# A change to a kernel

A Trainium2 kernel in raw Bass. Each change is traced through the code before it is run; then its result is given, and at the end why.

## The inputs

From the reference program:

~~~python
D_MODEL = 2048
BATCH = 1
SEQ = 256
DEPTH = 1
GRID_W = 64
CTX_LEN = 256
EPS = 1e-6
MLA_HEADS = 8
MLA_NOPE = 128
MLA_ROPE = 64
MLA_V = 128
MLA_Q_RANK = 512
MLA_KV_RANK = 512
MLA_SCALE = (MLA_NOPE + MLA_ROPE) ** -0.5
ROPE_BASE = 10000.0
NA_HEADS = 4
NA_HEAD_DIM = 128
NA_KH = 8
NA_KW = 16
NA_SCALE = NA_HEAD_DIM ** -0.5
FN_GROUPS = 4
FN_CH = 128
MLA_WIDTH = MLA_HEADS * MLA_V
NA_WIDTH = NA_HEADS * NA_HEAD_DIM
FN_WIDTH = FN_GROUPS * FN_CH
MIX_WIDTH = MLA_WIDTH + NA_WIDTH + FN_WIDTH
IN_SPLITS = (MLA_Q_RANK, MLA_KV_RANK, MLA_ROPE, NA_WIDTH, NA_WIDTH, NA_WIDTH, FN_WIDTH)
IN_COLS = sum(IN_SPLITS)
D_FF = 5632
CONV_W = 3
Q_BLOCK = 128
HEAD_DIM = 64
A_Q_HEADS = 16
A_KV_HEADS = 4
A_GROUP = A_Q_HEADS // A_KV_HEADS
WINDOW = 128
B_HEADS = 16
BLOCK = 128
D_FF_2 = ((8 * D_MODEL // 3 + 255) // 256) * 256
A_Q_W = A_Q_HEADS * HEAD_DIM
A_KV_W = A_KV_HEADS * HEAD_DIM
B_W = B_HEADS * HEAD_DIM
IN_WIDTH = sum(IN_SPLITS_2)
_drawn_inputs = setup_inputs
def setup_inputs(seed=0):
    out = dict(first_inputs(seed))
    for name, value in second_inputs(seed + 1).items():
        if name != "x":
            out[name + "_2"] = value
    return out
def setup_inputs(seed=0):
    import zlib
    import numpy as np
    out = dict(_drawn_inputs(seed))
    spreads = {}
    factors = {'g_attn': 7.577,
     'g_ffn': 3.292,
     'g_q': 8.0,
     'g_kv': 8.0,
     'na_rpb': 8.0,
     'conv_b': 4.058,
     'norm_mix_g_2': 5.144,
     'sink_logits_2': 17.777,
     'norm_ffn_g_2': 4.065,
     'norm_final_g_2': 7.653}
    for name, (base, spread) in spreads.items():
        noise = np.random.default_rng([zlib.crc32(name.encode()), seed]).standard_normal(out[name].shape)
        drawn = base * np.exp(spread * noise) if base else spread * noise
        out[name] = __import__('jax').numpy.asarray(drawn.astype(out[name].dtype))
    for name, factor in factors.items():
        out[name] = (out[name] * factor).astype(out[name].dtype)
    return out
~~~

## The kernel

This version passes the check below. Parts that the changes do not touch are left out, as marked.

~~~python
from contextlib import ExitStack
import numpy as np
import concourse.bass as bass
from concourse import mybir
F32 = mybir.dt.float32
F32R = mybir.dt.float32r
ALU = mybir.AluOpType
ACT = mybir.ActivationFunctionType
AX_X = mybir.AxisListType.X
P = 128
D = 2048
T = 256
KT = D // P
FF = 5632
FT = FF // P
R = 4
LEAD = R
CH = 1024
GW = 512
CPG = KT // 2
EPS = 1e-6
BIG = 1e30
MLA_H, NOPE, ROPE, VD, RANK = 8, 128, 64, 128, 512
RT = RANK // P
MLA_SCALE = (NOPE + ROPE) ** -0.5
NA_H, NA_ROWS, GRID_W, NA_KH, NA_KW = 4, 4, 64, 8, 16
NA_SCALE = 128 ** -0.5
FN_G = 4
HEADS = MLA_H + NA_H
# ... lines 30 to 47 left out
BASE = {}
N_CHUNKS = 0
for _s, _g, _n in STAGES:
    BASE[_s] = N_CHUNKS
    N_CHUNKS += _g * _n
N_EXTRA = 4 * D // GW * CPG
EXTRA = {}
# ... lines 55 to 58 left out
for _i in range(len(_pace) + 4):
    if _i >= 10 and _left:
        _spare += _pace[_i - 6] - 1
        _n = min(int(_spare), 3, _left)
        if _n:
            EXTRA[BASE["cq"] + _i] = _n
            _spare -= _n
            _left -= _n
# ... lines 67 to 85 stand in the diff
               ("out", 16), ("up", 88), ("down", 16), ("qa", 8), ("kva", 2), ("qkb", 16),
               ("gates", 32), ("bra", 16), ("brb", 16), ("out2", 16), ("up2", 88), ("down2", 16)):
    SUMS[_s] = N_SUMS
    N_SUMS += _n
# ... lines 90 to 96 left out
for _i, (_s, _n) in enumerate((("x", KT), ("ctx", KT), ("ckv", RT), ("cq", RT),
                               ("ffn", KT), ("fin", KT), ("mix2", KT), ("ffn2", KT), ("fin2", KT))):
    NORM[_s] = (_t, 0, _i, _n)
    _t += 0 if _s == "fin" else _n
def plus(base, it, per):
    return base if it is None else it * per + base
def host_tables():
# ... lines 104 to 132 left out
    col = np.arange(GRID_W)[None, :]
# ... lines 134 to 142 left out
def two_blocks(nc, xT, ctxT, vecs_d, w_mod, w_in, w_uq, w_ukv, rpb, w_fnet, w_out, w_up, w_down,
# ... lines 144 to 146 left out
    with ctx:
        def sem(name):
            return ctx.enter_context(nc.semaphore(name))
        top = [-(-nc.sbuf_base // 32) * 32]
        def place(name, shape, dt=F32, at=None):
            size = 4 * int(np.prod(shape[1:]))
            if at is None:
                at = top[0]
                top[0] += -(-size // 32) * 32
            assert at + size <= nc.sbuf_usable_end, (name, at + size - nc.sbuf_usable_end)
            return nc.alloc_sbuf_tensor_at(name, shape, dt, offset=at), at
        raw, _ = place("raw", [P, R, CH])
        hi, _ = place("hi", [P, R, CH], F32R)
        lo, _ = place("lo", [P, R, CH], F32R)
        x, _ = place("x", [P, KT, T])
        pair, _ = place("pair", [P, KT, 2, T], F32R)
        tmp, tmp_at = place("tmp", [P, 4, T])
        base, _ = place("base", [P, 2 * P + 2])
        ident, ones, pick = base[:, 0:P], base[:, P:2 * P], base[0:4, 2 * P:2 * P + 2]
        vecs, _ = place("vecs", [P, NV])
        mod, _ = place("mod", [P, 2, 6 * KT])
        csil, _ = place("csil", [P, KT, 2])
        csplit, _ = place("csplit", [P, KT, 4], F32R)
        gain, _ = place("gain", [P, 3, KT])
        std, _ = place("std", [P, T])
        rinv, _ = place("rinv", [P, 2, T])
        small, _ = place("small", [P, 8 * 24])
        rope, rope_at = place("rope", [P, 2 * T + P])
        cos, sin, rot = rope[:, 0:T], rope[:, T:2 * T], rope[:, 2 * T:2 * T + P]
        reg = top[0]
        K1 = 1024
        ctxpair, _ = place("ctxpair", [P, KT, 2, T], F32R, reg)
        cq, _ = place("cq", [P, RT, T], at=reg + 32 * K1)
        mrows, _ = place("mrows", [P, 2, GW], at=reg + 32 * K1)
        ckv, _ = place("ckv", [P, RT, 2, T], at=reg + 36 * K1)
        cqn, _ = place("cqn", [P, RT, 2, T], F32R, reg + 44 * K1)
        ckvn, _ = place("ckvn", [P, 2, RT, 2, T], F32R, reg + 52 * K1)
        kre, _ = place("kre", [P, 2, T], at=reg + 68 * K1)
        kro, _ = place("kro", [P, 2, T], at=reg + 70 * K1)
        qn, _ = place("qn", [P, NA_H, T], at=reg + 72 * K1)
        kn, _ = place("kn", [P, NA_H, 2, T], at=reg + 76 * K1)
        vn, _ = place("vn", [P, 4, GW], at=reg + 84 * K1)
        f_sb, _ = place("f_sb", [P, 2, GW], at=reg + 92 * K1)
        ctx_x, _ = place("ctx_x", [P, KT, T], at=reg + 76 * K1)
        dft, _ = place("dft", [P, 4 * T + 2 * P], at=reg)
        wfn, _ = place("wfn", [P, FN_G, P], at=reg + 5 * K1)
        uv, _ = place("uv", [P, FN_G, 2 * T], at=reg + 7 * K1)
        spec, _ = place("spec", [P, FN_G, T], at=reg + 15 * K1)
        knope, _ = place("knope", [P, MLA_H, 2, T], at=reg)
        v_sb, _ = place("v_sb", [P, 4, MLA_H * VD], at=reg + 16 * K1)
        qnope, _ = place("qnope", [P, MLA_H, T], at=reg + 32 * K1)
        qrope, _ = place("qrope", [P, MLA_H // 2, T], at=reg + 40 * K1)
        prob, _ = place("prob", [P, 2, 2, 2 * T], at=reg + 44 * K1)
        probT, _ = place("probT", [P, 2, 4, T], at=reg + 52 * K1)
        bias, _ = place("bias", [P, NA_H, 2, T], at=reg + 60 * K1)
        late, _ = place("late", [P, 4, GW], at=reg + 80 * K1)
        hid, _ = place("hid", [P, FT, 2, T], F32R, reg)
        sq_acc, _ = place("sq_acc", [P, 2, 2, T], at=reg + 88 * K1)
        sq_slot, _ = place("sq_slot", [P, 2, 2, T], at=reg + 92 * K1)
        gate, _ = place("gate", [P, 4, T], at=reg + 88 * K1)
        val, _ = place("val", [P, 4, T], at=reg + 92 * K1)
        qa, _ = place("qa", [P, PAIRS, T], at=reg)
        ka, _ = place("ka", [P, 2, T], at=reg + 8 * K1)
        va, _ = place("va", [P, 2, A_KV * HD], at=reg + 10 * K1)
        qkb, _ = place("qkb", [P, 2 * PAIRS, T], at=reg + 12 * K1)
        vb, _ = place("vb", [P, 2, B_H * HD], at=reg + 28 * K1)
        gates, _ = place("gates", [P, 2 * KT, T], at=reg + 36 * K1)
        W3 = 3 * P
        sa, _ = place("sa", [P, 2, 2, W3], at=reg + 68 * K1)
        saT, _ = place("saT", [P, 2, 2, W3], at=reg + 74 * K1)
        sp_, _ = place("sp_", [P, 2, 2, W3], at=reg + 80 * K1)
        zb, _ = place("zb", [P, 3, 2, W3], at=reg + 86 * K1)
        lnb, _ = place("lnb", [P, 2, W3], at=tmp_at)
        dist, _ = place("dist", [P, 2 * P], at=tmp_at + 3 * K1)
        stick, _ = place("stick", [P, 4 * P], at=rope_at)
        pair2, _ = place("pair2", [P, KT, 2, T], F32R, reg)
        ps = ctx.enter_context(nc.psum_tensor("ps", [P, 8, 512], F32))
        def vec(name, i=0, n=1, it=None, per=0):
            o = VEC[name][0] + i
            if it is None:
                return vecs[:, o:o + n]
            return vecs[:, bass.ds(it * per + o, n)]
        landed = [sem(f"landed{i}") for i in range(R)]
        s_x, s_ctx, s_vecs, s_tabs = sem("x_landed"), sem("ctx_landed"), sem("vecs_landed"), sem("tabs_landed")
# ... lines 231 to 236 stand in the diff
        sq_ready, sq_used, std_ready, rinv_ready = sem("sq_ready"), sem("sq_used"), sem("std_ready"), sem("rinv_ready")
        scaled, norm_hi, norm_lo = sem("scaled"), sem("norm_hi"), sem("norm_lo")
        zeroed = sem("zeroed")
        turned, rope_mul, roped = sem("turned"), sem("rope_mul"), sem("roped")
        uv_done, uv_copied, spec_done, spec_copied, fn_done = (sem("uv_done"), sem("uv_copied"), sem("spec_done"),
                                                              sem("spec_copied"), sem("fn_done"))
        o_hi, o_lo = sem("o_hi"), sem("o_lo")
        scores, biased, maxed, negmax = sem("scores"), sem("biased"), sem("maxed"), sem("negmax")
        exps, recips, probs = sem("exps"), sem("recips"), sem("probs")
        flipped, flips_copied, mixed = sem("flipped"), sem("flips_copied"), sem("mixed")
        bias_masked = sem("bias_masked")
        resid = sem("resid")
        centre, sides, silu_done, prod = sem("centre"), sem("sides"), sem("silu_done"), sem("prod")
        hid_hi, hid_lo = sem("hid_hi"), sem("hid_lo")
        tmp_read, qb_scaled, gated, merged = (sem("tmp_read"), sem("qb_scaled"),
                                                         sem("gated"), sem("merged"))
        m_hi, m_lo = sem("m_hi"), sem("m_lo")
        sw_scores, sw_biased, sw_max, sw_neg = sem("sw_scores"), sem("sw_biased"), sem("sw_max"), sem("sw_neg")
        sw_exps, sw_sum, sw_probs, sw_flip, sw_flipc = (sem("sw_exps"), sem("sw_sum"), sem("sw_probs"),
                                                       sem("sw_flip"), sem("sw_flipc"))
        sb_z, sb_zb, sb_ln, sb_sp, sb_suffix, sb_d, sb_a = (sem("sb_z"), sem("sb_zb"), sem("sb_ln"), sem("sb_sp"),
                                                           sem("sb_suffix"), sem("sb_d"), sem("sb_a"))
        sb_step = sem("sb_step")
        sq_piece, sq_added, sq_sum, mix_ms, x_between = (sem("sq_piece"), sem("sq_added"), sem("sq_sum"), sem("mix_ms"),
                                                         sem("x_between"))
# ... lines 262 to 267 stand in the diff
            prev = p - R
            if prev >= len(SEQ):
                e.wait_ge(lo_ready, plus(prev - N_EXTRA + 1, it, per))
            elif prev >= 0:
                kind, i = SEQ[prev]
# ... lines 273 to 279 stand in the diff
        def split_view(part, c, k, n):
            return part[:, c % R, 0:k * n].rearrange("p (k n) -> p k n", k=k)
        def pieces(c, *parts):
            r = raw[:, slot(c), :]
            ds = [p[:, c % R, :] for p in parts]
            if BASE["kr"] <= c < BASE["kr"] + 2:
                src = r[:, 0:CH // 2].rearrange("p (k n) -> p k n", n=ROPE)
                ds = [d.rearrange("p (k j n) -> p k j n", j=2, n=ROPE) for d in ds]
                return [[d[:, :, j] for d in ds] + [src] for j in range(2)]
            if BASE["uq"] <= c < BASE["ukv"]:
                n = 2 * 2 * (NOPE + ROPE)
                src = r[:, 0:n].rearrange("p (k m n) -> p k m n", k=2, m=2)
                ds = [d[:, 0:n].rearrange("p (k n) -> p k n", k=2) for d in ds]
                plain = [d[:, :, 0:2 * NOPE].rearrange("p k (m n) -> p k m n", m=2) for d in ds]
                rotary = [d[:, :, 2 * NOPE:].rearrange("p k (m n) -> p k m n", m=2) for d in ds]
                return [plain + [src[:, :, :, 0:NOPE]], rotary + [src[:, :, :, NOPE:]]]
            if BASE["qa"] <= c < BASE["kva"]:
                return [[d[:, k * GW:(k + 1) * GW].rearrange("p (i a d) -> p i a d", i=4, a=2) for d in ds]
                        + [r[:, k * GW:(k + 1) * GW].rearrange("p (a i d) -> p i a d", i=4, a=2)] for k in range(2)]
# ... lines 299 to 305 stand in the diff
                    m = e.activation(h, r, ACT.Copy)
                m.then_inc(hi_ready, 1)
        def split_lo(e, a, b, it=None, per=0):
            for c in range(a, min(b, N_CHUNKS)):
                e.wait_ge(hi_ready, plus(c + 1, it, per))
                for l, h, r in pieces(c, lo, hi):
                    m = e.tensor_tensor(l, r, h.bitcast(F32), ALU.subtract)
# ... lines 313 to 337 stand in the diff
            e.wait_ge(extra_used, 2 * CPG * b)
            for i in range(a, b):
                for m in range(4):
                    col = 4 * (i - a) + m
                    r = e.matmul(ps[:, bank, col:col + 1], late_acc(i)[:, m * P:(m + 1) * P], ones[:, 0:1],
                                 start=True, stop=True)
            r.then_inc(mod_sum, 1)
        def late_bias(e, n, a, b, bank):
            e.wait_ge(mod_sum, n)
            o = 2 * KT + 4 * a
            k = 4 * (b - a)
            e.tensor_tensor(mod[:, 0, o:o + k], ps[:, bank, 0:k], vec("b_mod", o, k), ALU.add).then_inc(late_mod, 1)
        def group(e, c0, n_chunks, kpc, w, jobs, it=None, per=0, need=None):
            for ch in range(n_chunks):
                c = c0 + ch
                e.wait_ge(lo_ready, plus(c + 1, it, per))
                for k in range(kpc):
                    kt = ch * kpc + k
                    if need is not None:
                        need(kt)
                    last = jobs(kt, split_view(hi, c, kpc, w)[:, k], split_view(lo, c, kpc, w)[:, k],
                                kt == 0, kt == n_chunks * kpc - 1)
                last.then_inc(weights_used, 1)
# ... lines 361 to 371 left out
            e.matmul(out, ahi, wlo, start=False, stop=False)
            return e.matmul(out, ahi, whi, start=False, stop=last)
        @block.sync
# ... lines 375 to 386 stand in the diff
                load(e, c, raw_view(c, 2, GW), wm[:, 2 * ch:2 * ch + 2, col:col + GW])
                if c == 6:
                    e.dma_start(x[:], xT.rearrange("(t p) n -> p t n", p=P)).then_inc(s_x, 16)
                if c == 22:
                    e.dma_start(ctx_x[:], ctxT.rearrange("(t p) n -> p t n", p=P)).then_inc(s_ctx, 16)
            def stream(w, stage, col, g=0, it=None, per=0, col_per=0, kts=2, n=GW, chunks=CPG):
                wv = w.rearrange("(t p) n -> p t n", p=P)
                for ch in range(chunks):
# ... lines 395 to 401 stand in the diff
                    stream(w_in, stage, col, kts=8, n=ROPE, chunks=2)
                else:
                    stream(w_in, stage, col)
            for g in range(4):
                stream(w_uq, "uq", g * 384, g, n=384, chunks=2)
            for g in range(4):
                stream(w_ukv, "ukv", g * GW, g, chunks=2)
# ... lines 409 to 417 stand in the diff
            ffn_stream(w_up, w_down, "up", "down")
            for g in range(2):
                stream(w_in2, "qa", g * GW, g)
            stream(w_in2, "kva", 1024)
            with e.Fori(0, 2) as j:
# ... lines 423 to 443 left out
        def _(e):
# ... lines 445 to 453 left out
            for r in range(NA_ROWS):
                a0 = NA_KH - 1 - r
                src = rpb[:, :, a0:a0 + NA_ROWS, :].rearrange("w h a c -> w h (a c)")
                e.dma_start(bias[(r % 2) * GRID_W:(r % 2 + 1) * GRID_W, :, r // 2, :], src).then_inc(s_bias, 16)
# ... lines 458 to 485 left out
        def square(e, n, src, scale=None):
# ... lines 487 to 490 left out
            else:
                e.activation(sq_slot[:, n % 2, 0], src[:, 0], ACT.Square, scale=scale[:, 0:1])
                e.activation(sq_slot[:, n % 2, 1], src[:, 1], ACT.Square, scale=scale[:, 1:2]).then_inc(sq_piece, 1)
        def add_square(e, n, acc, first, apart=1):
# ... lines 495 to 512 left out
        def inv_rms(e, name, slot=0):
# ... lines 514 to 517 left out
        def norm_scale(e, name, t, src, g, slot=0, out=None):
# ... lines 519 to 560 left out
        SH1, SC1, GT1, SH2, SC2, GT2 = (KT * i for i in range(6))
        def modv(which, off, t, n=1):
# ... lines 563 to 576 left out
        def _(e):
# ... lines 578 to 612 left out
            e.wait_ge(sums_ready, SUMS["ckv"] + 8)
# ... lines 614 to 618 left out
            e.activation(rinv[:].rearrange("p s t -> p (s t)"), ps[:, STAT["ckv"], :], ACT.Sqrt, bias=vec("eps"),
                         scale=1.0 / RANK).then_inc(std_ready, 1)
# ... lines 621 to 641 left out
            for g in range(FN_G):
                e.wait_ge(fn_done, g + 1)
                e.activation(pair[:, HEADS + g, 0, :], ps[:, 4 + g, 0:T], ACT.Copy).then_inc(o_hi, 1)
# ... lines 645 to 650 left out
            for i in range(HEADS + 2):
# ... lines 652 to 660 left out
                if i < HEADS:
                    for t in range(2):
# ... lines 663 to 667 left out
                        e.activation(prob[:, i % 2, t, :], src, ACT.Exp, bias=small[:, 24 + n:25 + n],
                                     scale=MLA_SCALE if i < MLA_H else 1.0,
# ... lines 670 to 677 left out
                    e.wait_ge(resid, RES["out"] + 4 * g + 2 * i + 2)
                    square(e, SQ["ffn"] + 2 * g + i, x[:, 4 * g + 2 * i:4 * g + 2 * i + 2, :])
            root(e, "ffn")
# ... lines 681 to 699 stand in the diff
                            e.activation(gate[:, m, :], tmp[:, m, :], ACT.Silu).then_inc(silu_done, 1)
                    for m in range(4):
# ... lines 702 to 715 stand in the diff
                    square(e, n + 2 * g + i, x[:, 4 * g + 2 * i:4 * g + 2 * i + 2, :])
            def down_splits(stage, norm):
                at = BASE[stage] + LEAD + CPG
                end = BASE[stage] + 4 * (FT // 2) + LEAD
                for g in range(4):
                    e_g = BASE[stage] + (g + 1) * (FT // 2) + LEAD
# ... lines 722 to 727 left out
                    for i in range(2):
                        e.wait_ge(resid, RES[stage] + 4 * g + 2 * i + 2)
# ... lines 730 to 736 left out
            e.activation(std[:], rinv[:, 1, :], ACT.Sqrt, bias=vec("eps")).then_inc(std_ready, 1)
            norm_hi_part(e, "mix2", SRC["mix2"][2])
            for g in range(2):
                for m in range(4):
                    e.wait_ge(sums_ready, SUMS["qa"] + 4 * g + m + 1)
                    e.activation(qa[:, 4 * g + m, :], tmp[:, m, :], ACT.Copy, scale=HD ** -0.5).then_inc(tmp_read, 1)
# ... lines 743 to 753 left out
            e.wait_ge(sums_ready, SUMS["qkb"] + 16)
            e.activation(qkb[:, 0:PAIRS, :], qkb[:, 0:PAIRS, :], ACT.Copy, scale=HD ** -0.5).then_inc(qb_scaled, 1)
# ... lines 756 to 762 left out
            with e.Fori(0, 4) as j:
                for g in range(2):
                    split_hi(e, b + g * CPG, b + (g + 1) * CPG, j, 2 * CPG)
                    for m in range(4):
                        e.wait_ge(sums_ready, plus(SUMS["gates"] + 4 * g + m + 1, j, 8))
                        e.activation(gates[:, bass.ds(j * 8 + 4 * g + m, 1), :].rearrange("p a t -> p (a t)"),
                                     tmp[:, m, :], ACT.Sigmoid).then_inc(tmp_read, 1)
            e.wait_ge(tmp_read, 8 + 2 * KT)
            e.dma_start(dist[:], dist_tab).then_inc(s_dist, 16)
            for i in range(PAIRS + 2):
                if i < PAIRS:
# ... lines 774 to 778 left out
                    e.activation(lnb[:], lnb[:], ACT.Exp, scale=-1.0).then_inc(sb_step, 1)
                    e.wait_ge(sb_step, 2 * i + 2)
                    e.activation(lnb[:], lnb[:], ACT.Ln, bias=1.0).then_inc(sb_ln, 1)
# ... lines 782 to 789 left out
                if i < PAIRS:
# ... lines 791 to 793 left out
                    for h in range(2):
                        for b_ in range(2):
                            q = slice(0, P) if b_ == 0 else slice(P, W3)
                            k = 2 * h + b_
                            e.activation(sa[:, i % 2, h, q], sa[:, i % 2, h, q], ACT.Exp,
                                         bias=small[:, 136 + k:137 + k],
# ... lines 800 to 826 left out
        def _(e):
# ... lines 828 to 941 left out
            for g in range(4):
# ... lines 943 to 945 left out
                e.tensor_tensor(tmp[:, g % 2, :], ps[:, g, 0:T], sin, ALU.mult).then_inc(rope_mul, 1)
                e.tensor_tensor(qrope[:, g, :], qrope[:, g, :], cos, ALU.mult).then_inc(roped, 1)
                e.wait_ge(rope_mul, 3 + g)
                e.wait_ge(roped, 5 + 2 * g)
                e.tensor_tensor(qrope[:, g, :], qrope[:, g, :], tmp[:, g % 2, :], ALU.add).then_inc(roped, 1)
# ... lines 951 to 963 left out
            for i in range(HEADS + 2):
                if i == 1:
                    e.wait_ge(s_bias, 16 * NA_ROWS)
                    e.wait_ge(s_dft, 48)
                    for h in range(NA_H):
                        v = bias[:, h].rearrange("p t (a c) -> p (t a) c", c=GRID_W)
                        mk = tmp[:, 3, 0:GRID_W].unsqueeze(1).to_broadcast([P, 2 * NA_ROWS, GRID_W])
                        e.tensor_tensor(v, v, mk, ALU.add).then_inc(bias_masked, 1)
                if i < HEADS:
                    for t in range(2):
                        n = 2 * i + t
                        e.wait_ge(scores, n + 1)
                        if i >= MLA_H:
# ... lines 977 to 983 left out
                            e.tensor_scalar(pb[:, T:2 * T], bk[:, T:2 * T], NA_SCALE, None, ALU.mult).then_inc(biased, 1)
# ... lines 985 to 990 left out
                        e.tensor_scalar(small[:, 24 + n:25 + n], small[:, n:n + 1],
                                        -(MLA_SCALE if i < MLA_H else 1.0), None, ALU.mult).then_inc(negmax, 1)
# ... lines 993 to 997 left out
                if i < HEADS:
                    for t in range(2):
                        n = 2 * i + t
                        e.wait_ge(exps, n + 1)
                        e.reciprocal(small[:, 72 + n:73 + n], small[:, 48 + n:49 + n]).then_inc(recips, 1)
# ... lines 1003 to 1016 stand in the diff
                    if it is None:
                        xt = x[:, t, :]
                        gv = None if gt is None else modv(0, gt, t)
                    else:
                        xt = x[:, bass.ds(it * per_t + t, 1), :].rearrange("p a t -> p (a t)")
                        gv = None if gt is None else mod[:, 0, bass.ds(it * per_t + gt + t, 1)]
                    e.wait_ge(sums_ready, plus(SUMS[stage] + t + 1, it, per_t))
                    e.scalar_tensor_tensor(out=xt, in0=tmp[:, m, :], scalar=1.0 if gv is None else gv, in1=xt,
                                           op0=ALU.mult, op1=ALU.add).then_inc(resid, 1)
            def onto_x(at, stage, size, gt, end, squared):
                b = BASE[stage]
                for g in range(4):
# ... lines 1029 to 1033 left out
                    for m in range(4):
                        if g:
                            e.wait_ge(resid, RES[stage] + 4 * (g - 1) + m + 1)
# ... lines 1037 to 1041 left out
                    residual(stage, g, gt, tiles=[3])
                    squared(g)
                return at
            def squared(name):
                def add(g):
                    for i in range(2):
# ... lines 1048 to 1082 stand in the diff
                    for m in range(4):
                        sum_out(m, tmp[:, m, :])
                        if conv and m:
                            taps(0, gate, m - 1)
                        c = b + LEAD + CPG + 2 * m
# ... lines 1088 to 1098 stand in the diff
                        if m == 3:
                            hidden_low(0)
                        c = b + LEAD + 2 * CPG + 2 * m
                        split_lo(e, c, c + 2, j, 2 * CPG)
# ... lines 1103 to 1108 stand in the diff
                    add_square(e, SQ["fin"] + 4 * g + i, sq_acc[:, i % 2], g == 0 and i < 2, 2)
            ffn("up", "down", 0, True, GT2, squared_twice)
            inv_rms(e, "fin")
            e.tensor_tensor(rinv[:, 1, :], rinv[:, 0, :], rinv[:, 0, :], ALU.mult).then_inc(mix_ms, 1)
            e.wait_ge(mix_ms, 1)
            e.wait_ge(sq_sum, 6)
            e.scalar_tensor_tensor(out=rinv[:, 1, :], in0=ps[:, STAT["mix2"], 0:T], scalar=1.0 / D, in1=rinv[:, 1, :],
                                   op0=ALU.mult, op1=ALU.mult).then_inc(mix_ms, 1)
            def block1_out(t):
                e.scalar_tensor_tensor(out=x[:, t, :], in0=x[:, t, :], scalar=vec("g_final", t), in1=rinv[:, 0, :],
                                       op0=ALU.mult, op1=ALU.mult).then_inc(x_between, 1)
# ... lines 1120 to 1148 left out
            with e.Fori(0, 2) as j:
                for g in range(2):
                    split_lo(e, b + LEAD + g * CPG, b + LEAD + (g + 1) * CPG, j, 2 * CPG)
                    e.wait_ge(weights_used, plus(b + (g + 1) * CPG, j, 2 * CPG))
# ... lines 1153 to 1158 left out
            with e.Fori(0, 4) as j:
                for g in range(2):
                    split_lo(e, b + LEAD + g * CPG, b + LEAD + (g + 1) * CPG, j, 2 * CPG)
                    e.wait_ge(weights_used, plus(b + (g + 1) * CPG, j, 2 * CPG))
                    e.wait_ge(tmp_read, plus(8 + 4 * g, j, 8))
                    for m in range(4):
                        sum_out(4 * g + m, tmp[:, m, :])
            e.wait_ge(tmp_read, 8 + 2 * KT)
            e.wait_ge(s_dist, 16)
            e.wait_ge(s_stick, 16)
            for i in range(PAIRS + 2):
                if i < PAIRS:
# ... lines 1171 to 1173 left out
                    for h in range(2):
                        s = -SLOPES[2 * i + h]
                        o = sa[:, i % 2, h]
                        e.scalar_tensor_tensor(out=o[:, 0:P], in0=dist[:, P:2 * P], scalar=s, in1=ps[:, h, 0:P],
                                               op0=ALU.mult, op1=ALU.add).then_inc(sw_biased, 1)
                        e.scalar_tensor_tensor(out=o[:, P:W3], in0=dist[:], scalar=s, in1=ps[:, h, P:W3],
                                               op0=ALU.mult, op1=ALU.add).then_inc(sw_biased, 1)
# ... lines 1181 to 1256 left out
        def _(e):
# ... lines 1258 to 1282 left out
            def wide(banks, acts, n=4):
                def jobs(kt, whi, wlo, first, last):
                    for m in range(n):
                        for bk, act in zip(banks, acts):
                            r = features(e, bk + m, whi[:, m * P:(m + 1) * P], wlo[:, m * P:(m + 1) * P], act(kt),
                                         first, last)
                    return r
                return jobs
            def px(kt):
# ... lines 1292 to 1368 left out
            for g in range(4):
                if g:
                    e.wait_ge(sums_ready, SUMS["ukv"] + 4 * g)
# ... lines 1372 to 1383 left out
            e.wait_ge(sums_ready, SUMS["ukv"] + 16)
            e.wait_ge(rows_copied, ROWS["ukv"] + 16)
            def out_chunks(a, b):
                jobs = wide([0], [px])
                for c in range(a, b):
                    e.wait_ge(lo_ready, BASE["out"] + c + 1)
                    e.wait_ge(o_lo, FN_G + min(2 * c + 2, HEADS) if c < HEADS // 2 else FN_G + HEADS)
# ... lines 1391 to 1395 left out
            for i in range(HEADS + 2):
                if i == HEADS:
                    e.wait_ge(biased, 2 * 2 * NA_H)
                    e.wait_ge(exps, 2 * HEADS - 2 * NA_H)
# ... lines 1400 to 1439 left out
            e.wait_ge(o_lo, FN_G + HEADS)
            e.wait_ge(late_mod, 2)
            for g in range(1, 4):
                if g >= 2:
# ... lines 1444 to 1459 stand in the diff
                    for g in range(2):
                        e.wait_ge(sums_ready, plus(SUMS[s_down] - 4 + 4 * g, j, 8))
                        group(e, BASE[s_down] + g * FT // 2, FT // 2, 2, GW,
                              wide([4 * g], [lambda kt: hid[:, kt]]), j, FT, need=hidden)
                e.wait_ge(sums_ready, SUMS[s_down] + 16)
# ... lines 1465 to 1469 left out
            e.wait_ge(sums_ready, SUMS["qa"] + 4)
# ... lines 1471 to 1478 left out
            e.wait_ge(sums_ready, SUMS["kva"] + 2)
            with e.Fori(0, 2) as j:
                for g in range(2):
                    e.wait_ge(sums_ready, plus(SUMS["qkb"] - 4 + 4 * g, j, 8))
                    group(e, BASE["qkb"] + g * CPG, CPG, 2, GW, wide([4 - 4 * g], [px]), j, 2 * CPG)
            e.wait_ge(sums_ready, SUMS["qkb"] + 16)
# ... lines 1485 to 1491 left out
            with e.Fori(0, 4) as j:
                for g in range(2):
                    e.wait_ge(sums_ready, plus(SUMS["gates"] - 4 + 4 * g, j, 8))
                    group(e, BASE["gates"] + g * CPG, CPG, 2, GW, wide([4 * g], [px]), j, 2 * CPG)
            e.wait_ge(sums_ready, SUMS["gates"] + 32)
# ... lines 1497 to 1508 left out
            for i in range(PAIRS + 2):
# ... lines 1510 to 1559 left out
                if i >= 2:
# ... lines 1561 to 1563 left out
                    for br in range(2):
# ... lines 1565 to 1570 left out
                        for h in range(2):
# ... lines 1572 to 1575 left out
                            hv = hq // 4 if br == 0 else hq
# ... lines 1577 to 1599 left out
def toeplitz(rpb):
    wide = np.zeros(rpb.shape[:2] + (2 * GRID_W - 1,), rpb.dtype)
# ... lines 1602 to 1649 left out
~~~

## The check

Each version is built for the chip and then run in the instruction-level simulator with its race detector on. The run must end, and the outputs must be finite and agree with the reference within bounds. A version can fail by a data race, a semaphore race, a deadlock, NaN or inf, wrong values, a read of memory that it has not written, or a refusal by the build. The simulator fills memory that was never written with NaN and refuses most reads of bytes that still belong to an earlier tile.

## Change 1, to the kernel above

~~~diff
--- before.py
+++ after.py
@@ -67,19 +67,30 @@
 assert _left == 0, _left
 for _i in range(CPG):
     EXTRA[BASE["ukv"] + CPG // 2 + _i] = 2
-ATT_EXTRA = 24
-for _i in range(R, 28):
-    EXTRA[BASE["out"] + _i] = 1
-IN_X = 13
+for _i in range(16):
+    EXTRA[BASE["out"] + 5 + _i * 3 // 2] = 1
+IN_X = 10
+TURN = 2 * CPG
+UP_X = 8
+for _j in range(UP_X):
+    for _i in (2, 5, 8, 11):
+        EXTRA[BASE["up"] + _j * TURN + _i] = 1
+IN_TURN = 4
+X_END = BASE["up"] + UP_X * TURN
 SEQ = []
-for _c in range(BASE["up"]):
+for _c in range(X_END):
     SEQ.append(("weights", _c))
-    for _ in range(EXTRA.get(_c, 0) + (ATT_EXTRA if _c == BASE["out"] + R - 1 else 0)):
+    for _ in range(EXTRA.get(_c, 0)):
         SEQ.append(("extra", sum(q[0] == "extra" for q in SEQ)))
-assert SEQ[-1][0] == "weights" and len(SEQ) == BASE["up"] + N_EXTRA and N_EXTRA % R == 0
+assert all(q[0] == "weights" for q in SEQ[-R:]) and len(SEQ) == X_END + N_EXTRA and N_EXTRA % R == 0
 POS = {q: i for i, q in enumerate(SEQ)}
 def position(c):
-    return POS[("weights", c)] if c < BASE["up"] else c + N_EXTRA
+    return POS[("weights", c)] if c < X_END else c + N_EXTRA
+def loads_per(c, per):
+    return per + IN_TURN if BASE["up"] <= c < X_END else per
+def extra_tile(i):
+    n = 12 * CPG
+    return (i // CPG, i % CPG) if i < n else (12 + (i - n) % 4, (i - n) // 4)
 SUMS = {}
 N_SUMS = 0
 for _s, _n in (("cq", 4), ("ckv", 8), ("kr", 2), ("qn", 4), ("kn", 8), ("uq", 12), ("ukv", 16),
@@ -231,6 +242,7 @@
         s_dft, s_bias, s_stick, s_dist = sem("dft_landed"), sem("bias_landed"), sem("stick_landed"), sem("dist_landed")
         mod_rows, mod_turned, hi_ready, lo_ready, weights_used = sem("mod_rows"), sem("mod_turned"), sem("hi_ready"), sem("lo_ready"), sem("weights_used")
         sums_ready, rows_copied = sem("sums_ready"), sem("rows_copied")
+        late_zero = sem("late_zero")
         csplit_hi, csplit_lo = sem("csplit_hi"), sem("csplit_lo")
         extra_used, mod_sum, late_mod, x_again = sem("extra_used"), sem("mod_sum"), sem("late_mod"), sem("x_again")
         silu_c, mod_ready, gain_ready = sem("silu_c"), sem("mod_ready"), sem("gain_ready")
@@ -262,6 +274,20 @@
         mixed2, o2_hi, o2_lo = sem("mixed2"), sem("o2_hi"), sem("o2_lo")
         stored = sem("stored")
         block = ctx.enter_context(nc.Block())
+        def hid_tile(j, j0, m):
+            if j is None:
+                return hid[:, 4 * j0 + m]
+            return hid[:, bass.ds(j * 4 + (4 * j0 + m), 1), :, :].rearrange("p a s t -> p (a s) t")
+        def for_turns(e, stage, turn):
+            if stage == "up":
+                with e.Fori(0, UP_X - 1) as j:
+                    turn(j, 0)
+                turn(None, UP_X - 1)
+                with e.Fori(0, 11 - UP_X) as j:
+                    turn(j, UP_X)
+            else:
+                with e.Fori(0, 11) as j:
+                    turn(j, 0)
         def slot(c):
             return position(c) % R
         def load(e, p, dst, src, it=None, per=0):
@@ -273,7 +299,7 @@
                 if kind == "weights":
                     e.wait_ge(lo_ready, plus(i + 1, it, per))
                 else:
-                    e.wait_ge(extra_used, 2 * (i + 1))
+                    e.wait_ge(extra_used, plus(2 * (i + 1), it, 2 * IN_TURN))
             e.dma_start(dst, src).then_inc(landed[p % R], 16)
         def raw_view(p, k, n):
             return raw[:, p % R, 0:k * n].rearrange("p (k n) -> p k n", k=k)
@@ -299,7 +325,7 @@
             return [ds + [r]]
         def split_hi(e, a, b, it=None, per=0):
             for c in range(a, min(b, N_CHUNKS)):
-                e.wait_ge(landed[slot(c)], plus(16 * (position(c) // R + 1), it, 16 * per // R))
+                e.wait_ge(landed[slot(c)], plus(16 * (position(c) // R + 1), it, 16 * loads_per(c, per) // R))
                 if c >= R:
                     e.wait_ge(weights_used, plus(c - R + 1, it, per))
                 for h, r in pieces(c, hi):
@@ -313,25 +339,28 @@
                 m.then_inc(lo_ready, 1)
                 if EXTRA.get(c, 0):
                     i = SEQ[position(c) + 1][1]
-                    accumulate(e, i, i + EXTRA[c])
-        def late_acc(i):
-            if i < IN_X:
-                return x[:, 2 * (i % 8):2 * (i % 8) + 2, :].rearrange("p a t -> p (a t)")
-            return late[:, i - IN_X, :]
-        def accumulate(e, a, b):
+                    accumulate(e, i, i + EXTRA[c], it)
+        def late_acc(g):
+            if g < IN_X:
+                return x[:, 2 * (g % 8):2 * (g % 8) + 2, :].rearrange("p a t -> p (a t)")
+            return late[:, g - (IN_X if g < 12 else 12), :]
+        def accumulate(e, a, b, it=None):
             for i in range(a, b):
                 p = POS[("extra", i)]
-                e.wait_ge(landed[p % R], 16 * (p // R + 1))
-                acc = late_acc(i // CPG)
+                e.wait_ge(landed[p % R], plus(16 * (p // R + 1), it, 16 * (TURN + IN_TURN) // R))
+                g, ch = extra_tile(i)
+                acc = late_acc(g)
                 for k in range(2):
-                    kt = 2 * (i % CPG) + k
-                    w, c = raw_view(p, 2, GW)[:, k, :], csil[:, kt, 0:1]
-                    if kt == 0:
-                        if 8 <= i // CPG < IN_X:
+                    kt = 2 * ch + k
+                    w = raw_view(p, 2, GW)[:, k, :]
+                    c = csil[:, kt, 0:1] if it is None else \
+                        csil[:, bass.ds(it * 2 + kt, 1), 0:1].rearrange("p a b -> p (a b)")
+                    if kt == 0 and g < 12:
+                        if 8 <= g < IN_X:
                             e.wait_ge(mod_sum, 1)
                         e.tensor_scalar(acc, w, c, None, ALU.mult).then_inc(extra_used, 1)
                     else:
-                        e.wait_ge(extra_used, 2 * i + k)
+                        e.wait_ge(extra_used, plus(2 * i + k if g < 12 or k else 2 * i - 6, it, 2 * IN_TURN))
                         e.scalar_tensor_tensor(out=acc, in0=w, scalar=c, in1=acc, op0=ALU.mult, op1=ALU.add)\
                             .then_inc(extra_used, 1)
         def late_sums(e, a, b, bank):
@@ -375,12 +404,14 @@
         def _(e):
             e.dma_start(vecs[:], vecs_d).then_inc(s_vecs, 16)
             wm = w_mod.rearrange("(t p) n -> p t n", p=P)
-            def extras(p):
+            def extras(p, it=None):
                 while p + 1 < len(SEQ) and SEQ[p + 1][0] == "extra":
                     p += 1
                     i = SEQ[p][1]
-                    ch, col = i % CPG, 2 * D + i // CPG * GW
-                    load(e, p, raw_view(p, 2, GW), wm[:, 2 * ch:2 * ch + 2, col:col + GW])
+                    g, ch = extra_tile(i)
+                    col = 2 * D + g * GW
+                    rows = slice(2 * ch, 2 * ch + 2) if it is None else bass.ds(it * 2 + 2 * ch, 2)
+                    load(e, p, raw_view(p, 2, GW), wm[:, rows, col:col + GW], it)
             for c in range(8 * CPG):
                 g, ch = c // CPG, c % CPG
                 col = (D + g * GW) % (2 * D)
@@ -395,7 +426,7 @@
                     p = position(BASE[stage] + g * chunks + ch)
                     cols = slice(col, col + n) if it is None else bass.ds(it * col_per + col, n)
                     load(e, p, raw_view(p, kts, n), wv[:, kts * ch:kts * (ch + 1), cols], it, per)
-                    extras(p)
+                    extras(p, it)
             for stage, col in (("cq", 0), ("ckv", 512), ("kr", 1024), ("qn", 1088), ("kn", 1600), ("vn", 2112),
                                ("f", 2624)):
                 if stage == "kr":
@@ -409,9 +440,10 @@
             for g in range(4):
                 stream(w_out, "out", g * GW, g)
             def ffn_stream(up, down, s_up, s_down):
-                with e.Fori(0, 11) as j:
-                    stream(up, s_up, 0, 0, j, 2 * CPG, GW)
-                    stream(up, s_up, FF, 1, j, 2 * CPG, GW)
+                def turn(j, j0):
+                    stream(up, s_up, j0 * GW, 2 * j0, j, TURN, GW)
+                    stream(up, s_up, FF + j0 * GW, 2 * j0 + 1, j, TURN, GW)
+                for_turns(e, s_up, turn)
                 with e.Fori(0, 2) as j:
                     for g in range(2):
                         stream(down, s_down, g * GW, g, j, FT, 2 * GW, chunks=FT // 2)
@@ -681,19 +713,20 @@
             norm_hi_part(e, "ffn", SRC["ffn"][2], SRC["ffn"][3])
             def ffn(s_up, s_down, n_ffn, conv):
                 b = BASE[s_up]
-                with e.Fori(0, 11) as j:
+                def turn(j, j0):
+                    b = BASE[s_up] + TURN * j0
                     def centre_tap(group, buf, m):
                         e.activation(buf[:, m, :], tmp[:, m, :], ACT.Identity,
-                                     bias=vec("conv_b", FT * group + m, 1, j, 4),
-                                     scale=vec("conv_w", 2 * FT + FT * group + m, 1, j, 4)).then_inc(centre, 1)
+                                     bias=vec("conv_b", FT * group + m + 4 * j0, 1, j, 4),
+                                     scale=vec("conv_w", 2 * FT + FT * group + m + 4 * j0, 1, j, 4)).then_inc(centre, 1)
                     def hidden(m):
-                        e.wait_ge(prod, plus(44 * n_ffn + m + 1, j, 4))
-                        e.activation(hid[:, bass.ds(j * 4 + m, 1), 0, :].rearrange("p a t -> p (a t)"), val[:, m, :],
+                        e.wait_ge(prod, plus(44 * n_ffn + m + 1 + 4 * j0, j, 4))
+                        e.activation(hid_tile(j, j0, m)[:, 0, :], val[:, m, :],
                                      ACT.Copy).then_inc(hid_hi, 1)
                     for m in range(4):
                         c = b + LEAD + CPG + 2 * m
                         split_hi(e, c, c + 2, j, 2 * CPG)
-                        e.wait_ge(sums_ready, plus(SUMS[s_up] + m + 1, j, 8))
+                        e.wait_ge(sums_ready, plus(SUMS[s_up] + m + 1 + 8 * j0, j, 8))
                         if conv:
                             centre_tap(0, gate, m)
                         else:
@@ -702,14 +735,15 @@
                         c = b + LEAD + 2 * CPG + 2 * m
                         split_hi(e, c, c + 2, j, 2 * CPG)
                         if conv:
-                            e.wait_ge(sides, plus(2 * m + 2, j, 16))
+                            e.wait_ge(sides, plus(2 * m + 2 + 16 * j0, j, 16))
                             e.activation(gate[:, m, :], gate[:, m, :], ACT.Silu).then_inc(silu_done, 1)
-                            e.wait_ge(sums_ready, plus(SUMS[s_up] + 4 + m + 1, j, 8))
+                            e.wait_ge(sums_ready, plus(SUMS[s_up] + 4 + m + 1 + 8 * j0, j, 8))
                             centre_tap(1, val, m)
                         if m >= 2:
                             hidden(m - 2)
                     hidden(2)
                     hidden(3)
+                for_turns(e, s_up, turn)
             def resid_squares(stage, g, n):
                 for i in range(2):
                     e.wait_ge(resid, RES[stage] + 4 * g + 2 * i + 2)
@@ -1003,14 +1037,7 @@
                         e.wait_ge(recips, n + 1)
                         pb = prob[:, i % 2, t, :]
                         e.tensor_scalar(pb, pb, small[:, 72 + n:73 + n], None, ALU.mult).then_inc(probs, 1)
-                if i < HEADS:
-                    a = IN_X * CPG - ATT_EXTRA + 2 * i
-                    accumulate(e, a, a + 2)
             late_bias(e, 2, 8, IN_X, 4)
-            e.wait_ge(late_mod, 2)
-            e.scalar_tensor_tensor(out=gain[:, 2, :], in0=mod[:, 0, SC2:SC2 + KT], scalar=1.0,
-                                   in1=vec("g_ffn", 0, KT), op0=ALU.add, op1=ALU.mult).then_inc(gain_ready, 1)
-            e.wait_ge(gain_ready, 3)
             def residual(stage, g, gt, it=None, per_t=0, tiles=range(4)):
                 for m in tiles:
                     t = 4 * g + m
@@ -1048,35 +1075,41 @@
                         add_square(e, SQ[name] + 2 * g + i, sq_acc[:, 0], g == 0 and i == 0)
                 return add
             at = onto_x(at, "out", CPG, GT1, BASE["up"] + LEAD, squared("ffn"))
-            late_bias(e, 3, IN_X, 16, 2)
+            late_bias(e, 3, IN_X, 12, 2)
+            e.memset(late[:], 0.0).then_inc(late_zero, 1)
             e.wait_ge(late_mod, 3)
+            e.scalar_tensor_tensor(out=gain[:, 2, :], in0=mod[:, 0, SC2:SC2 + KT], scalar=1.0,
+                                   in1=vec("g_ffn", 0, KT), op0=ALU.add, op1=ALU.mult).then_inc(gain_ready, 1)
+            e.wait_ge(gain_ready, 3)
+            e.wait_ge(late_zero, 1)
             inv_rms(e, "ffn")
             norm_apply(e, "ffn", *SRC["ffn"])
             def ffn(s_up, s_down, n_ffn, conv, gt, then):
-                b, u = BASE[s_up], SUMS[s_up]
-                with e.Fori(0, 11) as j:
+                u = SUMS[s_up]
+                def turn(j, j0):
+                    b = BASE[s_up] + TURN * j0
                     def taps(group, buf, m):
-                        e.wait_ge(centre, plus(4 * group + m + 1, j, 8))
+                        e.wait_ge(centre, plus(4 * group + m + 1 + 8 * j0, j, 8))
                         e.scalar_tensor_tensor(out=buf[:, m, 1:T], in0=tmp[:, m, 0:T - 1],
-                                               scalar=vec("conv_w", FT * group + m, 1, j, 4),
+                                               scalar=vec("conv_w", FT * group + m + 4 * j0, 1, j, 4),
                                                in1=buf[:, m, 1:T], op0=ALU.mult, op1=ALU.add).then_inc(sides, 1)
-                        e.wait_ge(sides, plus(8 * group + 2 * m + 1, j, 16))
+                        e.wait_ge(sides, plus(8 * group + 2 * m + 1 + 16 * j0, j, 16))
                         e.scalar_tensor_tensor(out=buf[:, m, 0:T - 1], in0=tmp[:, m, 1:T],
-                                               scalar=vec("conv_w", 4 * FT + FT * group + m, 1, j, 4),
+                                               scalar=vec("conv_w", 4 * FT + FT * group + m + 4 * j0, 1, j, 4),
                                                in1=buf[:, m, 0:T - 1], op0=ALU.mult, op1=ALU.add)\
                             .then_inc(sides, 1)
                     def product(m):
                         if conv:
                             taps(1, val, m)
-                            e.wait_ge(sides, plus(8 + 2 * m + 2, j, 16))
-                            e.wait_ge(silu_done, plus(m + 1, j, 4))
+                            e.wait_ge(sides, plus(8 + 2 * m + 2 + 16 * j0, j, 16))
+                            e.wait_ge(silu_done, plus(m + 1 + 4 * j0, j, 4))
                         else:
-                            e.wait_ge(sums_ready, plus(u + 4 + m + 1, j, 8))
+                            e.wait_ge(sums_ready, plus(u + 4 + m + 1 + 8 * j0, j, 8))
                         e.tensor_tensor(val[:, m, :], val[:, m, :] if conv else tmp[:, m, :], gate[:, m, :],
                                         ALU.mult).then_inc(prod, 1)
                     def hidden_low(m):
-                        e.wait_ge(hid_hi, plus(44 * n_ffn + m + 1, j, 4))
-                        hv = hid[:, bass.ds(j * 4 + m, 1), :, :].rearrange("p a s t -> p (a s) t")
+                        e.wait_ge(hid_hi, plus(44 * n_ffn + m + 1 + 4 * j0, j, 4))
+                        hv = hid_tile(j, j0, m)
                         e.tensor_tensor(hv[:, 1, :], val[:, m, :], hv[:, 0, :].bitcast(F32), ALU.subtract)\
                             .then_inc(hid_lo, 1)
                     e.wait_ge(weights_used, plus(b + CPG, j, 2 * CPG))
@@ -1088,11 +1121,13 @@
                         split_lo(e, c, c + 2, j, 2 * CPG)
                     if conv:
                         taps(0, gate, 3)
-                        e.wait_ge(sides, plus(8, j, 16))
+                        e.wait_ge(sides, plus(8 + 16 * j0, j, 16))
                     e.wait_ge(weights_used, plus(b + 2 * CPG, j, 2 * CPG))
+                    if conv and j is None:
+                        late_bias(e, 4, 12, 16, 0)
                     for m in range(4):
                         if not conv:
-                            e.wait_ge(silu_done, plus(44 * n_ffn + m + 1, j, 4))
+                            e.wait_ge(silu_done, plus(44 * n_ffn + m + 1 + 4 * j0, j, 4))
                         sum_out(4 + m, tmp[:, m, :])
                         if m:
                             product(m - 1)
@@ -1103,6 +1138,7 @@
                     product(3)
                     for m in (1, 2, 3):
                         hidden_low(m)
+                for_turns(e, s_up, turn)
                 onto_x(BASE[s_down] + LEAD + CPG, s_down, FT // 2, gt, BASE[s_down] + 4 * (FT // 2) + LEAD, then)
             def squared_twice(g):
                 for i in range(4):
@@ -1444,16 +1480,20 @@
                     e.wait_ge(sums_ready, SUMS["out"] + 4 * (g - 1))
                 group(e, BASE["out"] + g * CPG, CPG, 2, GW, wide([4 * (g % 2)], [px]))
             e.wait_ge(sums_ready, SUMS["out"] + 12)
-            late_sums(e, IN_X, 16, 2)
+            late_sums(e, IN_X, 12, 2)
             sum_squares(e, 28, sq_acc[:, 0], STAT["ffn"])
             e.wait_ge(late_mod, 3)
             def ffn(s_up, s_down, n_ffn, name, stat_no):
                 e.wait_ge(std_ready, stat_no)
-                with e.Fori(0, 11) as j:
+                def turn(j, j0):
                     for g in range(2):
-                        e.wait_ge(sums_ready, plus(SUMS[s_up] - 4 + 4 * g, j, 8))
-                        group(e, BASE[s_up] + g * CPG, CPG, 2, GW, wide([4 * g], [px]), j, 2 * CPG,
+                        e.wait_ge(sums_ready, plus(SUMS[s_up] - 4 + 4 * g + 8 * j0, j, 8))
+                        group(e, BASE[s_up] + (2 * j0 + g) * CPG, CPG, 2, GW, wide([4 * g], [px]), j, TURN,
                               need=normed(name))
+                    if s_up == "up" and j is None:
+                        late_sums(e, 12, 16, 0)
+                        e.wait_ge(late_mod, 4)
+                for_turns(e, s_up, turn)
                 def hidden(kt):
                     e.wait_ge(hid_lo, 44 * n_ffn + kt + 1)
                 with e.Fori(0, 2) as j:
~~~

### Trace

1. The hunks in order.
 - Schedule: `EXTRA` for "out" and "up", `IN_X` 13 to 10, `SEQ`, `position`, `loads_per`, `extra_tile`.
 - Semaphore `late_zero` is added.
 - `hid_tile` and `for_turns` are added; the load wait on `extra_used` gains a loop stride.
 - `split_hi`: the stride of `landed`.
 - `split_lo`, `late_acc`, `accumulate`: `x`, `late`, `csil`, `extra_used`.
 - The DMA queue: `extras` with a loop index, `ffn_stream` in turns.
 - ScalarE FFN: `j0` offsets in `conv_w`, `conv_b`, `prod`, `sides`, `sums_ready`, `hid`.
 - VectorE: attention extras removed, gain moved, memset of `late`, FFN turns, fourth `late_bias` from bank 0.
 - TensorE: `late_sums(e, IN_X, 12, 2)`, FFN turns, `late_sums(e, 12, 16, 0)`.

2. Counts. `N_EXTRA` is 4·2048/512·8 = 128. The old plan had 48 extras in "out" and 16 around "ukv", so 64 stand earlier. The new plan is 64 + 16 + 16 + 32 = 128. The first 80 are groups 0 to 9, which matches `IN_X = 10`. Extras 80 to 95 are groups 10 and 11, at out+5, 6, 8, 9, ..., 26, 27. Extras 96 to 127 lie in eight FFN turns at chunks 2, 5, 8, 11. The count closes.

3. Ring positions. A turn has 16 weights and 4 extras, 20 loads, divisible by R = 4, so slots repeat. Each slot takes five loads a turn, 80 on `landed`; `16 * loads_per(c, per) // R` is 16·20/4 = 80. The last four positions before each turn are weights (out+28 to out+31, then chunks 12 to 15), so the traced `lo_ready` waits repeat with stride 16. For an extra, `plus(2 * (i + 1), it, 2 * IN_TURN)` has stride 8, two increments for each of four extras. This closes.

4. Do the loop splits straddle `X_END`? Turn j splits b+12 to b+27. The first loop (j = 0 to 6) reaches chunk 96+27 = 123, under 128. The static turn 7 splits 124 to 139 with exact positions. The last loop starts at 140 with stride 16, 64 on `landed`. All three agree with `position`, and the turns number 7 + 1 + 3 = 11.

5. Extras inside the loop. The traced chunks with `EXTRA` are 18, 21, 24, 27, hence extras 100 to 103, `extra_tile` = (12..15, 1). With `it` = 6 the row pair is 7, the last. The wait at k = 0 is 2·100 − 6 = 194, exactly the second increment of extra 96, the previous writer of that tile. `csil[:, bass.ds(it * 2 + kt, 1), 0:1]` reduces to one column. The DMA side traces extras 96 to 99 at `it` = 0, rows `it * 2`, with turn 7 static at rows 14 to 15. These agree.

6. Bank 0 in turn 7. `late_sums(e, 12, 16, 0)` follows both groups. Has VectorE read bank 0? Group 1 needs `lo_ready` through chunk b+15. VectorE's split of those chunks sits in the m loop behind `sum_out(m, tmp[:, m, :])` for m = 0 and 1, and the Trainium skill states that VectorE's queue is strict FIFO, so the read of bank 0 comes first. `extra_used` reaches 256 in turn 6. VectorE's `late_bias(e, 4, 12, 16, 0)` waits for `mod_sum` 4 and TensorE then waits for `late_mod` 4 before turn 8 reuses the bank. No cycle appears. The columns are 32 + 48 = 80 to 95, the last of 96.

7. Memory of `late`. It lies at reg+80K to 88K, which is `hid` tiles 40 to 43. Those are written in turn 10; `late` is last read in turn 7 before `late_mod` 4. Groups 10 and 11 start at out+5 and out+17, later than the old first writes to those slots (out+4 and out+12), so the overlap with `kn` is no worse ordered than by the old splits at out+4 and out+12. The memset waits behind `mod_sum` 3 through `late_bias(e, 3, IN_X, 12, 2)`, so groups 10 and 11 have been read.

8. Extra 96, the first of turn 0, belongs to chunk up+2. It is not in any loop trip: turn 0 starts its splits at up+12. Where is up+2 split? VectorE runs `at = onto_x(at, "out", CPG, GT1, BASE["up"] + LEAD, squared("ffn"))`, whose end is up+4. The "down" call likewise ends at the next stage plus `LEAD`, and the later stages begin their own splits at `b + LEAD`. So the first four chunks of a stage that directly follows a residual pass are split by that pass. The body lines of `onto_x` that call the split are left out; the `end` argument and the later `b + LEAD` starts indicate that up+0 to up+3 fall inside it.

9. What does that split do? `split_lo` on up+2 finds `EXTRA` = 1 and calls `accumulate(e, 96, 97, None)`. The tile is (12, 0) and `late_acc(12)` is `late[:, 0, :]`. That same slot is group 10's, `late_acc(10)` = `late[:, 10 - 10]`. Because `kt == 0 and g < 12` is false, the operation adds into the slot after waiting only for `extra_used` 186, already met by extra 92.

10. Is group 10's read ordered before it? TensorE runs `late_sums(e, IN_X, 12, 2)` after the out groups, waiting for `sums_ready` out+12 and `extra_used` 192. Its matmuls read `late[:, 0]`. VectorE meets no `mod_sum` 3 wait until `late_bias(e, 3, IN_X, 12, 2)`, which stands after `onto_x`. The split of up+2 needs only that out's chunk 30 has been used (`weights_used` at c − R + 1) and `hi_ready`. Nothing printed orders the read of `late[:, 0]` against the two writes by extra 96, in either direction.

11. The values suffer as well. `e.memset(late[:], 0.0)` follows `onto_x`, so extra 96's contribution, 256 of the 2048 rows for group 12, is erased. A late read would also fold that contribution into group 10's part of the SC2 modulation. Extras 97 to 99 (up+5, 8, 11) lie past up+4, hence past the memset if split after `onto_x`.

12. Remaining places. `gain[:, 2, :]` is computed after `late_mod` 3 and before `norm_apply`. The GT2 column is written in turn 7 and read in the down residual, with TensorE's `late_mod` 4 wait and later `weights_used` between. `hid_tile` yields the same shape in both forms.

13. The loop arithmetic holds. The fault is extra 96 touching `late[:, 0]` while group 10 still occupies it. The race is met before the wrong GT2 value reaches an output, and it needs no particular timing to lack an order. The doubt is the left-out body of `onto_x`: if it stopped before up+2, this race would not arise. The forecast is a data race on `late`, with wrong values behind it.

Verdict before the run: it fails with a data race (chance of passing: 35 in 100).

### Result

The version failed with a data race.

~~~text
RaceCondition: Single-core race (core 0)
WRITE(late_89) without proper synchronization with prior op READ(late_89) which is PE instruction #2595, but this WRITE is only synchronized with PE instructions through #2578.
Prior Instruction I-13058 :  PE Matmult wait:S[extra_used]>=192 out=[dt.float32@ps_set+1024:[[4096, 128], [1, 1]]] in=[dt.float32@base_55_set+128:[[258, 128], [1, 1]], dt.float32@late_89_set:[[2048, 128], [1, 128]]] start_tensor_calc=True stop_tensor_calc=True tile_size=(128, 128) tile_position=(0, 0) 
Current Instruction I-7226 : DVE TensorScalarPtr wait:S[extra_used]>=186 out=[dt.float32@late_89_set:[[2048, 128], [1, 512]]] in=[dt.float32@raw_49_set+1024:[[4096, 128], [1, 512]], dt.float32@csil_58_set:[[32, 128], [1, 1]], dt.float32@late_89_set:[[2048, 128], [1, 512]]] op0=AluOpType.mult reverse0=False op1=AluOpType.add reverse1=False apply_transpose=False is_tensor_scalar_addr=False is_scalar_tensor_tensor=True is_tensor_tensor_scan=False negate_second_output=False  update:S[extra_used]++1
~~~

## Trying a fix

Steps 8 to 10 found this fault. PE instruction #2595 is the `late_sums` read of `late[:, 0]` behind `extra_used` 192. The DVE write behind `extra_used` 186 is extra 96, attached to up+2, ordered only through #2578. Every extra of turn 0 must therefore follow the memset; moving its chunk past up+3 supplies that.

~~~diff
--- before.py
+++ after.py
@@ -74,5 +74,5 @@
 UP_X = 8
 for _j in range(UP_X):
-    for _i in (2, 5, 8, 11):
+    for _i in (5, 7, 9, 11):
         EXTRA[BASE["up"] + _j * TURN + _i] = 1
 IN_TURN = 4
~~~

`onto_x` ends at up+4, so extra 96 at up+5 likely falls behind `mod_sum` 3, the memset and `late_zero`. A turn still has 20 loads, ends in four weights, and traces extras 100 to 103 at chunks 21, 23, 25, 27, so all strides hold. Step 11's erased sum is mended too. What remains is the left-out place of the split of up+4 to up+11, and any second fault in turn 7. Chance of passing: 82 in 100.

The patched version failed with a data race.

~~~text
RaceCondition: Single-core race (core 0)
WRITE(raw_49) without proper synchronization with prior op READ(raw_49) which is Activation instruction #386, but this WRITE is only synchronized with Activation instructions through #384. The current op is SDMA packets on HWDGE queue of SP (qSPDynamicHW) engines 0,1,2,3,4,5,6,7,8,9,10,11,12,13,14,15 (#287 on engine 0).
Prior Instruction I-3475 : ACT Activation wait:S[weights_used]>=R[Activation_tmp_3472] out=[dt.float32r@hi_50_set:[[4096, 128], [1, 1024]]] in=[dt.float32@raw_49_set:[[4096, 128], [1, 1024]], 0, 1, 0] func=ActivationFunctionType.Copy  update:S[hi_ready]++1
[cut]
~~~

### A second try, on top of the first

The run shows the first fault gone, since its race no longer stops the run, and another that it hid. The SP load writes `raw` while Activation #386, a `split_hi` of the slot, is ordered only through #384. `extras` passes `it` to `load` but no `per`, so `plus(i + 1, it, per)` has stride 0 on `lo_ready`. From the second trip an extra load whose slot last held weights waits for turn 0's count. With chunks 5, 7, 9, 11 the extras stand at positions 6, 9, 12, 15 of 20, whose predecessors 2, 5, 8, 11 all hold weights. The change's own layout had the slip at position 3, behind out+31. That `load` line of the change sets it off; a repair must supply the stride `TURN`, 16 chunks.

~~~diff
--- before.py
+++ after.py
@@ -412,5 +412,5 @@
                     col = 2 * D + g * GW
                     rows = slice(2 * ch, 2 * ch + 2) if it is None else bass.ds(it * 2 + 2 * ch, 2)
-                    load(e, p, raw_view(p, 2, GW), wm[:, rows, col:col + GW], it)
+                    load(e, p, raw_view(p, 2, GW), wm[:, rows, col:col + GW], it, TURN)
             for c in range(8 * CPG):
                 g, ch = c // CPG, c % CPG
~~~

Each extra load now waits for the `lo_ready` of the chunk four positions earlier in its own turn, and that split follows `hi_ready`, so the ScalarE read is ordered too. The chunk's split never depends on the later load, so no cycle arises. With `it` None the stride is ignored. Loads behind an extra already step by 8 on `extra_used`. A second hidden fault in turn 7 or the GT2 values is the remaining risk. Chance of passing: 84 in 100.

The patched version passed the check.

The pass confirms that both races are gone and that the values agree; the patched version was not run on a chip. It cures both faults and keeps the change, giving up only the spread 2, 5, 8, 11. The first forecast's "all strides hold" is false: the extra loads had stride 0 on `lo_ready`. The first try rested on left-out lines for where up+4 to up+11 are split; the pass bears its placement out.

## Why change 1 failed

By the first message, a write to bytes that another engine read must be ordered after that read. The old kernel gave groups 13 to 15 slots of their own.

The second rule: in a loop, a load's wait must advance with the last user of its slot. The old kernel had no extras in a loop.

A chip would be harmed (not run): the Trainium skill says engines meet only at semaphores, and by the code the late `e.memset(late[:], 0.0)` erases extra 96's 256 rows anyway.

The trace in hindsight. The forecast was right. Steps 9 and 10 decided it. Step 8 rested on the left-out body of `onto_x`; the result settles that up+2 is split before the `mod_sum` 3 wait.

Step 3 is false at "the traced `lo_ready` waits repeat with stride 16", since the extra loads pass no `per`. In the change's layout, the first extra of turns 1 to 6 reuses the slot of the previous turn's chunk 15, yet waits only for out+31; the static turn 7 waits for the right chunk. The first run stopped before showing this. The second run met the same slip at the moved positions, and the patched version passes with the stride supplied. Step 13's "The loop arithmetic holds" is false for the same reason.

Step 11's erased contribution follows from the code; no run showed it, as the first stopped at the race and the patched version splits extra 96 later.

To carry over. When extra work moves into a later stage and an accumulator slot is reused, find the earliest split that writes the new owner and check that it is ordered after the last read and the zeroing. In a looped load helper, check that every wait receives its stride.
